# A change to a kernel

A Trainium2 kernel in raw Bass. Each change is traced through the code before it is run; then its result is given, and at the end why.

## The inputs

From the reference program:

~~~python
D_MODEL = 1024
BATCH = 1
SEQ = 256
DEPTH = 2
HEAD_DIM = 64
SWA_Q_HEADS = 8
SWA_KV_HEADS = 2
SWA_G = SWA_Q_HEADS // SWA_KV_HEADS
DSA_Q_HEADS = 8
DSA_KV_HEADS = 1
DSA_G = DSA_Q_HEADS // DSA_KV_HEADS
IDX_HEADS = 8
IDX_DIM = 32
TOPK_MAX = 256
WINDOW = 128
BLOCK = 128
ROPE_THETA = 10000.0
PLE_DIM = 256
MIX_WIDTH = (SWA_Q_HEADS + DSA_Q_HEADS) * HEAD_DIM
D_FF = -(-(8 * D_MODEL) // (3 * 256)) * 256
DN_ALPHA = (2 * DEPTH) ** 0.25
DN_BETA = (8 * DEPTH) ** -0.25
LN_EPS = 1e-5
NEG = -1e30
IN_SIZES = (SWA_Q_HEADS * HEAD_DIM, SWA_KV_HEADS * HEAD_DIM, SWA_KV_HEADS * HEAD_DIM,
            DSA_Q_HEADS * HEAD_DIM, DSA_KV_HEADS * HEAD_DIM, DSA_KV_HEADS * HEAD_DIM,
            IDX_HEADS * IDX_DIM, IDX_DIM, IDX_HEADS)
IN_COLS = sum(IN_SIZES)
MEM_LEN = 256
MLA_HEADS = 8
MLA_NOPE = 64
MLA_ROPE = 32
MLA_V = 64
MLA_Q_RANK = 384
MLA_KV_RANK = 256
ROPE_BASE = 10000.0
NSA_HEADS = 8
NSA_KV_HEADS = 2
NSA_GROUP = NSA_HEADS // NSA_KV_HEADS
NSA_DH = 64
def setup_inputs(seed=0):
    out = dict(first_inputs(seed))
    for name, value in second_inputs(seed + 1).items():
        if name != "x":
            out[name + "_2"] = value
    return out
def setup_inputs(seed=0):
    import zlib
    import numpy as np
    out = dict(_drawn_inputs(seed))
    spreads = {}
    factors = {'attn_sinks': 8.0,
     'idx_k_g': 7.342,
     'idx_k_b': 8.0,
     'ln_in_g_2': 2.711,
     'ln_mem_g_2': 8.0,
     'ln_mem_b_2': 5.586,
     'mla_cq_g_2': 8.0,
     'mla_ckv_g_2': 8.0,
     'nsa_pe_k_2': 8.0,
     'nsa_w1_k_2': 3.11,
     'nsa_b1_k_2': 8.0,
     'nsa_w2_k_2': 3.294,
     'nsa_pe_v_2': 8.0,
     'nsa_b1_v_2': 8.0,
     'ffn_conv_b_2': 6.466}
    for name, (base, spread) in spreads.items():
        noise = np.random.default_rng([zlib.crc32(name.encode()), seed]).standard_normal(out[name].shape)
        drawn = base * np.exp(spread * noise) if base else spread * noise
        out[name] = __import__('jax').numpy.asarray(drawn.astype(out[name].dtype))
    for name, factor in factors.items():
        out[name] = (out[name] * factor).astype(out[name].dtype)
    return out
~~~

## The kernel

This version passes the check below. Parts that the changes do not touch are left out, as marked.

~~~python
from contextlib import ExitStack
import math
import numpy as np
import concourse.bass as bass
from concourse import mybir
F32 = mybir.dt.float32
F32R = mybir.dt.float32r
I32 = mybir.dt.int32
ALU = mybir.AluOpType
ACT = mybir.ActivationFunctionType
AX = mybir.AxisListType
P = 128
S = 256
NT = S // P
D = 1024
KD = D // P
L = 2
TC = 256
FF = 2816
FS = FF // TC
# ... lines 21 to 36 left out
NC = 15
# ... lines 38 to 41 left out
NL = 5
# ... lines 43 to 72 left out
    tiles = []
# ... lines 74 to 100 left out
            tiles.append(((2, "kv", lm, k), rows(w["xa_wkv_2"][lm])[:, :, k * TC:(k + 1) * TC]))
    for l in range(L):
        tiles.append(((1, "pp", l, 0), rows(w["w_pp"][l])))
# ... lines 104 to 114 left out
        tiles.append(((2, "w1", l, 0), rows(w["nsa_w1_k_2"][l])))
        tiles.append(((2, "w1", l, 1), rows(w["nsa_w1_v_2"][l])))
# ... lines 117 to 124 left out
def plan_extra(ti):
    extra = {}
# ... lines 127 to 155 left out
def build(nc, w, c, out):
    tiles, ti, geo = plan_tiles(w)
    extra = plan_extra(ti)
    n_tiles = len(tiles)
# ... lines 160 to 166 stand in the diff
        here = [e for e in extra if extra[e] == i]
        split_order += here + [i] if here and tiles[here[0]][0][1] == "in" else [i] + here
    rank = {i: q for q, i in enumerate(split_order)}
    load_order = []
    for i in range(n_tiles):
        load_order += [e for e in extra if extra[e] == i and tiles[e][0][1] == "in"]
        if i not in extra or tiles[i][0][1] != "in":
            load_order.append(i)
    def raw_room(i):
        return ring[seq[i] - NL] + 1 if seq[i] >= NL else 0
# ... lines 177 to 188 left out
    with ExitStack() as ctx:
        def sb(name, shape, dt=F32):
            return ctx.enter_context(nc.sbuf_tensor(name, [P] + shape, dt))
        def sem(name):
            return ctx.enter_context(nc.semaphore(name))
        with nc.sbuf_tensor("raw", [P, NL, 2048], F32) as raw:
# ... lines 195 to 197 left out
        xtok = sb("xtok", [NT, D])
        with nc.sbuf_tensor("sy", [P, 2, 2048], F32) as sy:
# ... lines 200 to 206 left out
        with nc.sbuf_tensor("r3r", [P, 4096], F32R) as r3r:
            pass
        r3 = sb("r3", [4096])
        rt = sb("rt", [2048])
        pt = sb("pt", [4, 512])
        plo = sb("plo", [512], F32R)
        with nc.sbuf_tensor("cblocks", [P, 2560], F32) as cblocks:
            pass
        rr = sb("rr", [2560], F32R)
# ... lines 216 to 240 left out
        memT = sb("memT", [KD, S])
        xraw = sb("xraw", [2048])
# ... lines 243 to 259 left out
        psw = ctx.enter_context(nc.psum_tensor("psw", [P, 4, 512], F32))
# ... lines 261 to 263 left out
        mem_turned = sem("mem_turned")
        mem_ready = sem("mem_ready")
        hi_ready = sem("hi_ready")
        lo_ready = sem("lo_ready")
        tile_done = sem("tile_done")
        ident_loaded = sem("ident_loaded")
        angles_loaded = sem("angles_loaded")
        consts_loaded = sem("consts_loaded")
        params_loaded = sem("params_loaded")
        x_loaded = [sem(f"x_loaded{t}") for t in range(NT)]
# ... lines 274 to 277 left out
        angles_ready = sem("angles_ready")
        sines_ready = sem("sines_ready")
# ... lines 280 to 283 left out
        x_ready = sem("x_ready")
        act_turned = sem("act_turned")
# ... lines 286 to 292 stand in the diff
        proj_ready = sem("proj_ready")
# ... lines 294 to 298 left out
        heads_turned = sem("heads_turned")
        heads_ready = sem("heads_ready")
# ... lines 301 to 317 left out
        mem_loaded = sem("mem_loaded")
# ... lines 319 to 358 left out
        prow = r3[:, 0:5 * P].rearrange("p (j c) -> p j c", j=5)
# ... lines 360 to 368 stand in the diff
        headT = r3[:, 0:13 * S].rearrange("p (b s) -> p b s", b=13)
# ... lines 370 to 377 stand in the diff
        def hidden(s):
# ... lines 379 to 383 left out
        ctmp = r3[:, 0:5 * S].rearrange("p (k s) -> p k s", k=5)
        mqT = r3[:, 0:H * S].rearrange("p (h s) -> p h s", h=H)
        mkT = r3[:, H * S:2 * H * S].rearrange("p (h s) -> p h s", h=H)
        nsaT = gb[:].rearrange("p a b -> p (a b)")[:, 0:6 * S].rearrange("p (b s) -> p b s", b=6)
        cT_hi = rr[:, 0:5 * S].rearrange("p (k s) -> p k s", k=5)
# ... lines 389 to 413 left out
        def tile_view(buf, i):
            return tile_flat(buf, i).rearrange("p (k c) -> p k c", k=tiles[i][1].shape[1])
        def loaded(i):
            if i in extra:
                return extra_loaded, 16 * (extra_use[i] + 1)
            return tile_loaded[seq[i] % NL], 16 * (seq[i] // NL + 1)
        def bank2(ps, b):
            return ps[:, b, :].rearrange("p (t c) -> p t c", t=2)
        def token_bank(g, t):
            return psw[:, 2 * t + g % 2, :]
        def turned_bank(t, b):
            return psa[:, 2 * t + b, :].rearrange("p (k s) -> p k s", k=4)
# ... lines 426 to 471 left out
        angle_dmas = [(inv[:], c["inv"])]
# ... lines 473 to 492 left out
        for l in range(L):
# ... lines 494 to 496 left out
            for i, kv in enumerate("kv"):
                add_param(0, b1_row(l, i), w[f"nsa_b1_{kv}_2"][l])
                add_param(0, pe_row(l, i), w[f"nsa_pe_{kv}_2"][l].rearrange("c d -> (c d)"))
# ... lines 500 to 503 left out
        n_const_dmas, n_param_dmas = len(const_dmas), len(param_dmas)
# ... lines 505 to 510 stand in the diff
                if x["place"] is gb2:
                    sp.wait_ge(x_ready, XR * (norms[(1, "1", 1)]["n"] + 1))
                elif x["n"]:
                    sp.wait_ge(x_ready, XR * max(z["n"] + 1 for z in norms.values() if z["place"] is gb and z["n"] < x["n"]))
                sp.dma_start(x["place"][:, 0, :], x["g"].partition_broadcast(P)).then_inc(gb_loaded, 16)
                sp.dma_start(x["place"][:, 1, :], x["b"].partition_broadcast(P)).then_inc(gb_loaded, 16)
            small = [(dst, src, consts_loaded) for dst, src in const_dmas]
            small += [(dst, src, params_loaded) for dst, src in param_dmas]
            for i in load_order:
                key = tiles[i][0]
                if key[1] == "xq" and key[3] == 2:
                    sp.wait_ge(pv_done, 2 * (unit0(2, key[2]) + 6))
                    for stored_half in kv_stored:
                        sp.wait_ge(stored_half, 16 * (8 + 4 * (key[2] + 1)))
                    load_gb(gb_before[i])
                elif key[1] == "xo" and key[3] == 0:
                    l = key[2]
                    mine = kv_halves[16 * l:16 * (l + 1)]
                    sp.dma_start(xkT, mine[0:8].rearrange("n p s -> p n s")).then_inc(kv_loaded, 16)
                    for t in range(NT):
                        sp.dma_start(xvt[:, t, :].rearrange("p (k c) -> p k c", k=4),
# ... lines 532 to 539 stand in the diff
                    sp.wait_ge(hid_ready, FS + 5)
                    sp.dma_start(rt[:], c["alibi"]).then_inc(alibi_loaded, 16)
                if key[1] == "pp":
                    if key[2] >= 1:
                        sp.wait_ge(x_ready, XR * (norms[(1, "1", key[2] - 1)]["n"] + 1))
                    sp.dma_start(ptok, w["p"][key[2], 0].rearrange("(t p) d -> p t d", p=P)).then_inc(p_loaded, 16)
                sp.dma_start(tile_view("raw", i), tiles[i][1]).then_inc(loaded(i)[0], 16)
                if i == 4:
                    for t in range(NT):
                        sp.dma_start(memory[:, t, :], w["mem_2"][0, t * P:(t + 1) * P, :]).then_inc(mem_loaded, 16)
# ... lines 550 to 561 stand in the diff
                    small = small[8:]
            sp.wait_ge(stored, 16 * NT)
            for stored_half in kv_stored:
                sp.wait_ge(stored_half, 16 * 8 * L)
        @block.tensor
        def _(pe):
            def take(key):
                pe.wait_ge(lo_ready, rank[ti[key]] + 1)
                return tile_view("hi", ti[key]), tile_view("lo", ti[key])
            def product(o, lh, ll, rh, rl, first, last):
                pe.matmul(o, lh, rh, start=first, stop=False)
                pe.matmul(o, lh, rl, start=False, stop=False)
                return pe.matmul(o, ll, rh, start=False, stop=last)
# ... lines 575 to 583 left out
            def token_stage(block, name, l, n, ready, head, tail, free=lambda g, t: None, before={}):
                for q, t in passes(n, head, tail):
# ... lines 586 to 589 left out
                    wh, wl = take(key)
# ... lines 591 to 593 left out
                    tok = slice(t * P, (t + 1) * P)
# ... lines 595 to 599 left out
                    if t == 1:
                        ins.then_inc(tile_done, 1)
                    elif whole:
                        ins.then_inc(part_done, 1)
            def latent_products(key, outs, ah, al):
                wh, wl = take(key)
                kt = wh.shape[1]
                for t in range(NT):
                    for k in range(kt):
                        tok = slice(t * P, (t + 1) * P)
# ... lines 610 to 612 left out
            def by_features(key, bank, ah, al, ready=None):
                wh, wl = take(key)
# ... lines 615 to 623 left out
            def norm_turns(key, t, src=xtok):
                for b in range(2):
                    pe.wait_ge(x_ready, XR * norms[key]["n"] + 2 * t + b + 1)
                    for kk in range(4):
                        k = 4 * b + kk
                        ins = pe.transpose(turned_bank(t, b)[:, kk, :], src[:, t, k * P:(k + 1) * P], ident[:])
                    ins.then_inc(mem_turned if key[1] == "mem" else act_turned, 1)
# ... lines 631 to 642 left out
                weight, piece = tile_view("raw", ti[key]), slice(half * P, (half + 1) * P)
# ... lines 644 to 709 left out
            def ffn(block, l, f0, norm_key, behind_up=lambda: None):
                def down(j, t, half):
                    g = f0 + j
                    pe.wait_ge(hid_ready, g + 1)
                    wh, wl = take((block, "d", l, j))
                    col = slice(half * 512, (half + 1) * 512)
                    hh, hl = hidden(j)
                    for kk in range(2):
                        tok = slice(kk * S + t * P, kk * S + (t + 1) * P)
# ... lines 719 to 721 left out
                for s in range(FS):
# ... lines 723 to 730 left out
                    for j in down_steps(s):
# ... lines 732 to 734 left out
                        ins.then_inc(tile_done, 1)
                for t in range(NT):
                    for half in range(2):
                        ins = down(FS - 2, t, half)
                        if t == 1 and half == 1:
                            ins.then_inc(tile_done, 1)
                        ins = down(FS - 1, t, half)
                        ins.then_inc(tile_done if t == 1 and half == 1 else part_done, 1)
            pe.wait_ge(ident_loaded, 16)
            p_turns(0, 0)
# ... lines 745 to 763 stand in the diff
                            ins = pe.transpose((psa if q < 2 else psw)[:, q % 4, j * S + t * P:j * S + (t + 1) * P],
                                               roped[:, t, b * P:(b + 1) * P], ident[:])
                    ins.then_inc(heads_turned, 1)
                def index_scores(t):
                    nk = (t + 1) * P
                    for h in range(H):
                        pr = slice(32 * (h % 4), 32 * (h % 4) + 32)
                        ins = pe.matmul(psa[:, h % 4, (h // 4) * S:(h // 4) * S + nk],
# ... lines 772 to 785 stand in the diff
                                               ident[0:n, 0:n])
                        ins.then_inc(params_turned, 1)
                    pe.wait_ge(qki_roped, NT * (l + 1))
                    head_turns(0)
                    head_turns(1)
# ... lines 791 to 793 left out
                def bank_free(g, t):
                    if g < 2:
                        pe.wait_ge(pp_ready, 4 * l + 2 * t + g + 1)
# ... lines 797 to 803 stand in the diff
                pe.wait_ge(proj_ready, 8 * (l + 1))
                for q in range(2, 8):
# ... lines 806 to 811 left out
                        pe.wait_ge(heads_ready, 8 * l + q - 3)
# ... lines 813 to 818 stand in the diff
                    lambda kind, h, t: headT[64 * (h // 4):64 * (h // 4) + 64, b0[kind] + h % 4, t * P:(t + 1) * P],
# ... lines 820 to 823 left out
                token_stage(1, "o", l, 4, (1, "mix", l), 0, 3, before={(3, 1): lambda: norm_turns((1, "1", l), 0)})
                token_stage(1, "pg", l, 4, (1, "1", l), 3, 0, before={(2, 0): lambda: norm_turns((1, "1", l), 1)})
# ... lines 826 to 833 left out
            for l in range(L):
                x_in = (2, "in", 0) if l == 0 else (2, "3", l - 1)
# ... lines 836 to 855 left out
                for q in range(5):
# ... lines 857 to 862 left out
                    for kk in range(2):
                        for t in range(NT):
                            if q < 2:
                                src = nqp[:, t, (2 * q + kk) * P:(2 * q + kk + 1) * P]
                            elif q == 2:
                                c0 = (KSL, KWN)[kk]
                                src = proj2[:, t, c0:c0 + P]
                            else:
                                src = kdup[:, t, 2 * (q - 3) + kk, :, :].rearrange("p e d -> p (e d)")
# ... lines 872 to 874 left out
                wh, wl = take((2, "ukv", l, 0))
                for t in range(NT):
                    for half in range(2):
                        for kk in range(2):
                            tok = slice(t * P, (t + 1) * P)
                            col = slice(half * 512, (half + 1) * 512)
# ... lines 881 to 897 left out
                    w1 = tile_view("raw", ti[key])
# ... lines 899 to 988 left out
        def _(act):
            nxt = [0]
            def split(i):
                act.wait_ge(*loaded(i))
                if i not in extra and hi_room(i):
                    act.wait_ge(tile_done, hi_room(i))
                nc.scalar.activation(tile_flat("hi", i), tile_flat("raw", i), ACT.Copy).then_inc(hi_ready, 1)
# ... lines 996 to 1003 left out
            def turned_hi(key, t, hi=xhi):
                for b in range(2):
                    act.wait_ge(act_turned, 4 * turn[key] + 2 * t + b + 1)
                    nc.scalar.activation(hi[:, 4 * b:4 * b + 4, t * P:(t + 1) * P], turned_bank(t, b),
                                         ACT.Copy).then_inc(act_hi, 1)
            def mixed_hi(key):
                for b in range(4):
                    act.wait_ge(act_turned, 4 * turn[key] + b + 1)
                    nc.scalar.activation(xhi[:, 2 * b:2 * b + 2, :], bank2(psa, b), ACT.Copy).then_inc(act_hi, 1)
            def evict(block, name, l, n, head, copy, before={}, behind={}):
                for q, t in passes(n, head, 0):
# ... lines 1015 to 1018 left out
                    if whole:
                        if t == 0:
                            act.wait_ge(part_done, part[(block, name, l, g)])
                        else:
                            act.wait_ge(tile_done, ti[key] + 1)
# ... lines 1024 to 1028 left out
            def around_norm(block, name, l, norm_key, by_features, extra_key):
# ... lines 1030 to 1032 left out
                turned_hi(norm_key, 0)
                serve((block, name, l, 2))
# ... lines 1035 to 1043 stand in the diff
                else:
                    act.wait_ge(kv_part, n // 2 + 1)
                if n >= 2:
                    act.wait_ge(kv_stored[n % 2], 16 * (n // 2))
                nc.scalar.activation(place, psa[:, 3, 0:TC], ACT.Copy).then_inc(kv_staged, 1)
                act.wait_ge(kv_staged, n + 1)
                act.dma_start(kv_halves[n], place).then_inc(kv_stored[n % 2], 16)
            def attention(block, l):
                first = 2 * unit0(block, l)
                count = 2 * sum(1 for x in units if x[0] == block and x[1] == l)
                for i in range(first, first + count + 3):
# ... lines 1055 to 1073 left out
                    if i - 3 >= first and i % 2 == 0:
                        kind, t = units[(i - 3) // 2][2:]
                        if kind != SLC:
                            j = mix_part(kind, t)
                            act.wait_ge(pv_done, i - 2)
                            nc.scalar.activation(xhi[:, 2 * j - 2 * t:2 * j - 2 * t + 4, t * P:(t + 1) * P],
                                                 psa[:, 2, :].rearrange("p (k s) -> p k s", k=4),
                                                 ACT.Copy).then_inc(mix_hi, 1)
                    if first <= i - 2 < first + count:
                        n = i - 2
                        for m in range(chunk0[n], chunk0[n + 1]):
                            act.wait_ge(pt_done, m + 1)
                            if m >= 4:
                                owner = max(x for x in range(len(chunk0) - 1) if chunk0[x] <= m - 4)
                                act.wait_ge(pv_done, owner + 1)
# ... lines 1089 to 1099 stand in the diff
                    for half in range(2):
                        if t and half:
                            act.wait_ge(tile_done, ti[(1, "pp", l, 0)] + 1)
                        else:
# ... lines 1104 to 1119 stand in the diff
                    nb = len(grp)
                    nc.scalar.activation(headT[:, grp[0]:grp[0] + nb, :],
                                         bank2(psa if q < 2 else psw, q % 4)[:, 0:nb, :], ACT.Copy).then_inc(heads_ready, 1)
                def rectified(t):
                    nk = (t + 1) * P
                    act.wait_ge(iscores_done, NT * l + t + 1)
                    if t == 1:
                        act.wait_ge(icomb_done, NT * l + 1)
# ... lines 1128 to 1140 stand in the diff
                        for j, n in enumerate(param_rows):
                            nc.scalar.activation(pcol[:, j, 0:n], psa[:, 2 + j // 4, (j % 4) * P:(j % 4) * P + n],
                                                 ACT.Copy)
                    heads_out(0)
                    heads_out(1)
                def proj_out(g, t):
                    c0, c1 = IN1_GROUPS[g]
# ... lines 1148 to 1157 stand in the diff
                    nc.scalar.activation(egate[:, 2 * g + t, :], token_bank(g, t), ACT.Exp,
                                         scale=-1.0).then_inc(pg_exp, 1)
                evict(1, "pg", l, 4, 3, gate_exp_out, {(1, 0): lambda: turned_hi((1, "1", l), 1)})
                for s in range(FS + 1):
                    f = FS * l + s
                    if s < FS:
# ... lines 1164 to 1166 left out
                        act.wait_ge(tile_done, ti[(1, "g", l, s)] + 1)
                        nc.scalar.activation(gact[:, f % 2, :], psw[:, 2 * (f % 2), :],
# ... lines 1169 to 1175 stand in the diff
                act.wait_ge(stored_half, 16 * 8)
            for l in range(L):
                x_in = (2, "in", 0) if l == 0 else (2, "3", l - 1)
                if l == 0:
                    turned_hi(x_in, 0)
                def latent_out():
                    for b in range(3):
                        act.wait_ge(c_turned, 3 * l + b + 1)
                        for kk in range(2 if b < 2 else 1):
                            k = 2 * b + kk
# ... lines 1186 to 1189 left out
                def proj2_out(g, t):
                    c0, c1 = IN2_GROUPS[g]
                    nc.scalar.activation(proj2[:, t, c0:c1], token_bank(g, t)[:, 0:c1 - c0],
                                         ACT.Copy).then_inc(proj2_ready, 1)
# ... lines 1194 to 1196 left out
                for j in range(2):
                    act.wait_ge(tile_done, ti[(2, "uq", l, j)] + 1)
                    nc.scalar.activation(qm[:, :, j * 384:(j + 1) * 384], psw[:, 2 * j:2 * j + 2, 0:384],
                                         ACT.Copy).then_inc(qm_ready, 1)
                    serve((2, "uq", l, j))
                for q in range(5):
                    act.wait_ge(nsa_turned, 5 * l + q + 1)
                    if q < 3:
                        nc.scalar.activation(nsaT[:, 2 * q:2 * q + 2, :], bank2(psa, q), ACT.Copy).then_inc(nsa_ready, 1)
                    else:
                        i = 2 * (q - 3)
                        nc.scalar.activation(cx[0:64, i:i + 2, :], bank2(psa, q % 4)[0:64], ACT.Copy)
                        nc.scalar.activation(cx[64:128, i:i + 2, 0:S - 1], bank2(psa, q % 4)[64:128, :, 1:S],
                                             ACT.Copy).then_inc(nsa_ready, 1)
                act.wait_ge(tile_done, ti[(2, "ukv", l, 0)] + 1)
                for t in range(NT):
                    kv = psw[:, 2 * t:2 * t + 2, :].rearrange("p b (h c) -> p (b h) c", h=4)
# ... lines 1214 to 1217 left out
                for b in range(4):
                    act.wait_ge(mla_turned, 8 * l + b + 1)
                    nc.scalar.activation(mqT[0:MD, 2 * b:2 * b + 2, :], bank2(psa, b)[0:MD], ACT.Copy).then_inc(mla_ready, 1)
                for i in range(2):
                    act.wait_ge(tile_done, ti[(2, "w1", l, i)] + 1)
# ... lines 1223 to 1279 left out
        def _(dve):
            nxt = [0]
            v = nc.vector
            def split(i):
                dve.wait_ge(hi_ready, rank[i] + 1)
                v.tensor_tensor(tile_flat("lo", i), tile_flat("raw", i), tile_flat("hi", i).bitcast(F32),
                                ALU.subtract).then_inc(lo_ready, 1)
# ... lines 1287 to 1295 left out
            def norm(key, x, t, signal=True):
                nm = norms[key]
                dve.drain()
                v.bn_aggr(meanvar[:, t, :], stats[:, t, 0:2, :])
                dve.drain()
                v.tensor_scalar(vare[:, t:t + 1], meanvar[:, t, 1:2], LN_EPS, None, ALU.add).then_inc(ln_var, 1)
                if t == 0 and "loads" in nm:
                    dve.wait_ge(gb_loaded, 32 * nm["loads"])
                v.scalar_tensor_tensor(out=x[:, t, :], in0=x[:, t, :], scalar=meanvar[:, t, 0:1],
                                       in1=nm["place"][:, 0, :], op0=ALU.subtract, op1=ALU.mult)
                scaled[0] += 1
                dve.wait_ge(ln_rstd, scaled[0])
                dve.drain()
                for half in range(2):
                    h = slice(half * 512, (half + 1) * 512)
                    ins = v.scalar_tensor_tensor(out=x[:, t, h], in0=x[:, t, h], scalar=rstd[:, t:t + 1],
                                                 in1=nm["place"][:, 1, h], op0=ALU.mult, op1=ALU.add)
                    if signal:
                        ins.then_inc(x_ready, 1)
            def half_stats(x, t):
                for half in range(2):
                    v.bn_stats(stats[:, t, half, :], x[:, t, half * 512:(half + 1) * 512])
            def turned_lo(key, t, hi=xhi, lo=xlo):
                tok = slice(t * P, (t + 1) * P)
                for b in range(2):
                    dve.wait_ge(act_hi, 4 * turn[key] + 2 * t + b + 1)
                    ks = slice(4 * b, 4 * b + 4)
                    v.tensor_tensor(lo[:, ks, tok], turned_bank(t, b), hi[:, ks, tok].bitcast(F32),
                                    ALU.subtract).then_inc(act_ready, 1)
            def mixed_lo(key):
                for b in range(4):
                    dve.wait_ge(act_hi, 4 * turn[key] + b + 1)
# ... lines 1328 to 1336 stand in the diff
                v.tensor_tensor(t1, x, bc(cos, nh), ALU.mult)
# ... lines 1338 to 1343 left out
            def attention(block, l, mask, scale, between=lambda step: None):
                first = 2 * unit0(block, l)
                count = 2 * sum(1 for x in units if x[0] == block and x[1] == l)
                for i in range(first, first + count + 3):
# ... lines 1348 to 1391 left out
                    if i - 3 >= first and i % 2 == 0:
                        kind, t = units[(i - 3) // 2][2:]
                        if kind != SLC:
                            j = mix_part(kind, t)
                            dve.wait_ge(mix_hi, mix0(block, l) + j + 1)
                            ks, tok = slice(2 * j - 2 * t, 2 * j - 2 * t + 4), slice(t * P, (t + 1) * P)
# ... lines 1398 to 1402 left out
            def residual_norm(block, name, l, norm_key, by_features, extra_key):
# ... lines 1404 to 1417 left out
                for half in range(2):
                    dve.wait_ge(tile_done, ti[(block, name, l, 2 * half + 1)] + 1)
# ... lines 1420 to 1427 left out
            def ffn_norm(block, l, norm_key, join, next_key=None, turn_key=None, early=True):
                key = (block, "d", l, FS - 1)
                def joined(t, half):
                    h = slice(half * 512, (half + 1) * 512)
                    if t and half:
                        dve.wait_ge(tile_done, ti[key] + 1)
# ... lines 1434 to 1448 left out
                if early:
                    turned_lo(turn_key, 0)
                joined(1, 1)
                norms_of(1)
                if turn_key is not None:
                    if not early:
                        turned_lo(turn_key, 0)
                    serve((block, "d", l, FS - 2))
                    serve(key)
                    turned_lo(turn_key, 1)
# ... lines 1459 to 1476 stand in the diff
                dve.drain()
                for t in range(NT):
                    v.tensor_scalar(angs[:, 0, t * 32:(t + 1) * 32], inv[:], pos_f[:, t:t + 1], None, ALU.mult)
                dve.drain()
                whole = float(np.float32(1 / (2 * math.pi)))
                magic = 1.5 * 2.0 ** 23
                c1 = 6.28125
                c2 = float(np.float32(np.round((2 * math.pi - c1) * 2 ** 20) / 2 ** 20))
                c3 = float(np.float32(2 * math.pi - c1 - c2))
                v.tensor_scalar(angs[:, 1, :], angs[:, 0, :], whole, magic, ALU.mult, ALU.add)
                v.tensor_scalar(angs[:, 2, :], angs[:, 0, :], whole, 0.25, ALU.mult, ALU.add)
                dve.drain()
                v.tensor_scalar(angs[:, 2, :], angs[:, 2, :], magic, -magic, ALU.add, ALU.add)
                v.tensor_scalar(angs[:, 1, :], angs[:, 1, :], -magic, None, ALU.add)
                dve.drain()
                for j in range(2):
                    src = angs[:, 0, :]
                    for cc in (c1, c2, c3):
                        v.scalar_tensor_tensor(out=angs[:, 4 + j, :], in0=angs[:, 1 + j, :], scalar=-cc, in1=src,
                                               op0=ALU.mult, op1=ALU.add)
                        src = angs[:, 4 + j, :]
                        dve.drain()
                v.tensor_scalar(angs[:, 5, :], angs[:, 5, :], math.pi / 2, None, ALU.add)
                dve.drain()
                v.tensor_scalar(angs[:, 4:6, :], angs[:, 4:6, :], 3.1415925, -3.1415925, ALU.min,
                                ALU.max).then_inc(angles_ready, 1)
            def tables():
                dve.wait_ge(sines_ready, 1)
                sn = angs[:, 4, :].rearrange("p (t c) -> p t c", t=NT)
                cs = angs[:, 5, :].rearrange("p (t c) -> p t c", t=NT)
                for half in range(2):
                    v.tensor_copy(cos64[:, :, 32 * half:32 * half + 32], cs)
                    v.tensor_copy(cos32[:, :, 16 * half:16 * half + 16], cs[:, :, 0:32:2])
                    v.tensor_scalar(sin64[:, :, 32 * half:32 * half + 32], sn, 2.0 * half - 1, None, ALU.mult)
# ... lines 1511 to 1528 stand in the diff
                    sc = iscore[:, t, 0:nk]
# ... lines 1530 to 1536 left out
                t1 = sy[:, 0, 0:640]
                t2 = sy[:, 0, 640:1280]
                for q in range(7):
# ... lines 1540 to 1545 stand in the diff
                        dve.drain()
                        for t in range(NT):
# ... lines 1548 to 1561 left out
                    if q == 2:
                        for t in range(NT):
# ... lines 1564 to 1566 left out
                            rope(x, cos32[:, t, :], sin32[:, t, :], a, b, [
                                (roped[:, t, 10 * P:12 * P].rearrange("p (h d) -> p h d", h=8), lambda z: z[:, 0:8, :]),
# ... lines 1569 to 1574 stand in the diff
                        dve.wait_ge(proj_ready, 8 * l + 4)
                        for t in range(NT):
# ... lines 1577 to 1633 left out
                for s in range(FS + 1):
                    f = FS * l + s
                    if s < FS:
# ... lines 1637 to 1640 left out
                        dve.wait_ge(tile_done, ti[(1, "u", l, s)] + 1)
                        dve.drain()
                        v.tensor_tensor(hidf, gact[:, f % 2, :], psw[:, 2 * (f % 2) + 1, :], ALU.mult)
                        dve.drain()
                        hh, hl = hidden(s)
                        if 2 <= s < FS - 1:
                            dve.wait_ge(tile_done, ti[(1, "d", l, s - 2)] + 1)
# ... lines 1648 to 1655 stand in the diff
                        if j < FS - 2:
                            serve((1, "d", l, j))
                    if s == 2:
                        for t in range(NT):
                            v.scalar_tensor_tensor(out=xtok[:, t, :], in0=xtok[:, t, :], scalar=ALPHA,
                                                   in1=ple[:, t, :], op0=ALU.mult, op1=ALU.add)
                def join(t, cols, ps):
                    v.tensor_tensor(xtok[:, t, cols], xtok[:, t, cols], ps, ALU.add)
# ... lines 1664 to 1667 left out
            for l in range(L):
                for k in range(8):
                    serve((2, "in", l, k))
                    if k == 3:
                        dve.wait_ge(proj2_ready, 8 * l + 4)
                        for j, (c0, n) in enumerate(((CQ, QR), (CKV, KVR))):
                            for t in range(NT):
                                src = proj2[:, t, c0:c0 + n]
# ... lines 1676 to 1681 left out
                        for j, (c0, n) in enumerate(((CQ, QR), (CKV, KVR))):
                            for t in range(NT):
                                src = proj2[:, t, c0:c0 + n]
# ... lines 1685 to 1725 left out
                for i in range(2):
                    dve.wait_ge(nsa_ready, 5 * l + 4 + i)
                    dve.drain()
                    for gr in range(2):
                        for jh in range(2):
                            src = cx[:, 2 * i + gr, :].rearrange("p (n r) -> p r n", r=16)[:, 0:16:2, jh:jh + NC]
# ... lines 1732 to 1796 left out
                for s in range(FS + 1):
                    f = FS * (L + l) + s
                    if s < FS:
# ... lines 1800 to 1821 left out
                        if 2 <= s < FS - 1:
                            dve.wait_ge(tile_done, ti[(2, "d", l, s - 2)] + 1)
                        v.tensor_copy(hh, hidf)
                        dve.drain()
                        v.tensor_tensor(hl, hidf, hh.bitcast(F32), ALU.subtract).then_inc(hid_ready, 1)
# ... lines 1827 to 1839 left out
        def _(pool):
            g = nc.gpsimd
            scaled = [0]
            def norm_scale(token_tiles=range(NT)):
                for t in token_tiles:
                    scaled[0] += 1
                    pool.wait_ge(ln_var, scaled[0])
                    g.tensor_tensor(rstd[:, t:t + 1], vare[:, t:t + 1], mhalf[:, t:t + 1],
# ... lines 1848 to 1858 stand in the diff
                for h0, h1 in ((0, H), (H, H + 2)):
# ... lines 1860 to 1915 left out
~~~

## The check

Each version is built for the chip and then run in the instruction-level simulator with its race detector on. The run must end, and the outputs must be finite and agree with the reference within bounds. A version can fail by a data race, a semaphore race, a deadlock, NaN or inf, wrong values, a read of memory that it has not written, or a refusal by the build. The simulator fills memory that was never written with NaN and refuses most reads of bytes that still belong to an earlier tile.

## Change 1, to the kernel above

~~~diff
--- before.py
+++ after.py
@@ -160,7 +160,7 @@
     ring = [i for i in range(n_tiles) if i not in extra]
     seq = {i: q for q, i in enumerate(ring)}
     extra_use = {i: e for e, i in enumerate(sorted(extra))}
-    halved = [i for i in ring if tiles[i][0][1] not in ("w1", "kv")]
+    halved = [i for i in ring if tiles[i][0][1] not in ("w1", "kv", "pp")]
     hseq = {i: q for q, i in enumerate(halved)}
     split_order = []
     for i in halved:
@@ -286,7 +286,6 @@
         act_hi = sem("act_hi")
         act_ready = sem("act_ready")
         p_turned = sem("p_turned")
-        p_hi = sem("p_hi")
         p_ready = sem("p_ready")
         pp_part = sem("pp_part")
         pp_ready = sem("pp_ready")
@@ -360,9 +359,9 @@
         angs = r3[:, 1024:1024 + 6 * NT * 32].rearrange("p (j c) -> p j c", j=6)
         iscore = r3[:, 13 * S:13 * S + NT * S].rearrange("p (t k) -> p t k", t=NT)
         dmask = r2[:, NT * 13 * P:NT * 13 * P + NT * S].rearrange("p (t k) -> p t k", t=NT)
-        memory = sy[:, 1, :].rearrange("p (t d) -> p t d", t=NT)
+        memory = xraw[:].rearrange("p (t d) -> p t d", t=NT)
         gb2 = r3[:, 0:2 * D].rearrange("p (i d) -> p i d", i=2)
-        gbm = r3[:, 2 * D:4 * D].rearrange("p (i d) -> p i d", i=2)
+        gbm = cblocks[:, 0:2 * D].rearrange("p (i d) -> p i d", i=2)
         soft = sy[:].rearrange("p b (h k) -> p b h k", h=H)
         proj1 = r1[:, 0:NT * IN1].rearrange("p (t c) -> p t c", t=NT)
         roped = r2[:, 0:NT * 13 * P].rearrange("p (t c) -> p t c", t=NT)
@@ -370,8 +369,7 @@
         relu = sy[:, 1, :].rearrange("p (h k) -> p h k", h=H)
         ple = rt[:].rearrange("p (t d) -> p t d", t=NT)
         ptok = pt[:, 0, :].rearrange("p (t d) -> p t d", t=NT)
-        pT_hi = [rr[:, 2048:2560].rearrange("p (k s) -> p k s", k=2), r3r[:, 0:512].rearrange("p (k s) -> p k s", k=2)]
-        pT_lo = [plo[:].rearrange("p (k s) -> p k s", k=2), r3r[:, 512:1024].rearrange("p (k s) -> p k s", k=2)]
+        pT = [cblocks[:, 2048:2560].rearrange("p (k s) -> p k s", k=2), r3[:, 0:512].rearrange("p (k s) -> p k s", k=2)]
         stage = [r1[:, 3584:4096].rearrange("p (b c) -> p b c", b=2), gb[:, 1, 512:1024].rearrange("p (b c) -> p b c", b=2)]
         hid_parts = [(rr[:, 512 * b:512 * b + 512], rr[:, 1024 + 512 * b:1024 + 512 * b + 512]) for b in range(2)]
         hid_parts += [(rr[:, 2048:2560], plo[:])]
@@ -505,6 +503,8 @@
         block = ctx.enter_context(nc.Block())
         @block.sync
         def _(sp):
+            for dst, src in angle_dmas:
+                sp.dma_start(dst, src).then_inc(angles_loaded, 16)
             sp.dma_start(ident[:], c["ident"]).then_inc(ident_loaded, 16)
             def load_gb(key):
                 x = norms[key]
@@ -532,8 +532,11 @@
                                      mine[8 + t:16:2].rearrange("k p c -> p k c")).then_inc(kv_loaded, 16)
                 elif i in gb_before:
                     load_gb(gb_before[i])
-                if i in extra and extra_use[i]:
-                    sp.wait_ge(tile_done, max(e for e in extra if e < i) + 1)
+                if i in extra:
+                    if extra_use[i]:
+                        sp.wait_ge(tile_done, max(e for e in extra if e < i) + 1)
+                    else:
+                        sp.wait_ge(mem_turned, 4)
                 elif i not in extra and raw_room(i):
                     sp.wait_ge(tile_done, raw_room(i))
                 if key == (1, "d", 1, FS - 1):
@@ -550,12 +553,10 @@
                     for j, vec in enumerate((w["ln_mem_g_2"], w["ln_mem_b_2"])):
                         sp.dma_start(gbm[:, j, :], vec.partition_broadcast(P)).then_inc(mem_loaded, 16)
                 if i == 0:
-                    for t in range(NT):
-                        sp.dma_start(xtok[:, t, :], w["x"][0, t * P:(t + 1) * P, :]).then_inc(x_loaded[t], 16)
+                    sp.dma_start(xtok[:, 0, :], w["x"][0, 0:P, :]).then_inc(x_loaded[0], 16)
                     load_gb((1, "in", 0))
                 if i == 1:
-                    for dst, src in angle_dmas:
-                        sp.dma_start(dst, src).then_inc(angles_loaded, 16)
+                    sp.dma_start(xtok[:, 1, :], w["x"][0, P:2 * P, :]).then_inc(x_loaded[1], 16)
                 if i >= 3:
                     for dst, src, arrived in small[0:8]:
                         sp.dma_start(dst, src).then_inc(arrived, 16)
@@ -745,19 +746,18 @@
             for l in range(L):
                 x_in = (1, "in", 0) if l == 0 else (1, "2", l - 1)
                 pe.wait_ge(p_ready, l + 1)
-                wh, wl = take((1, "pp", l, 0))
+                pe.wait_ge(*loaded(ti[(1, "pp", l, 0)]))
+                weight = tile_view("raw", ti[(1, "pp", l, 0)])
                 for t in range(NT):
-                    if t and l:
+                    if t:
                         norm_turns(x_in, 0)
                     for half in range(2):
                         for kk in range(2):
                             tok = slice(t * P, (t + 1) * P)
                             col = slice(half * 512, (half + 1) * 512)
-                            ins = product(psw[:, 2 * t + half, :], pT_hi[l][:, kk, tok], pT_lo[l][:, kk, tok],
-                                          wh[:, kk, col], wl[:, kk, col], kk == 0, kk == 1)
+                            ins = pe.matmul(psw[:, 2 * t + half, :], pT[l][:, kk, tok], weight[:, kk, col],
+                                            start=kk == 0, stop=kk == 1)
                         ins.then_inc(tile_done if t and half else pp_part, 1)
-                if l == 0:
-                    norm_turns(x_in, 0)
                 def head_turns(q):
                     for j, b in enumerate(head_groups[q]):
                         for t in range(NT):
@@ -772,14 +772,9 @@
                                         headT[pr, 10 + h // 4, t * P:(t + 1) * P], headT[pr, 12, 0:nk],
                                         start=True, stop=True)
                     ins.then_inc(iscores_done, 1)
-                def memory_turns():
+                def first_heads():
                     if l == 0:
                         pe.wait_ge(act_ready, 4 * (turn[x_in] + 1))
-                        for t in range(NT):
-                            norm_turns((2, "mem", 0), t, memory)
-                def first_heads():
-                    if l == 0:
-                        pe.wait_ge(mem_ready, 4)
                         pe.wait_ge(params_loaded, 16 * n_param_dmas)
                         for j, n in enumerate(param_rows):
                             ins = pe.transpose(psa[:, 2 + j // 4, (j % 4) * P:(j % 4) * P + n], prow[0:n, j, :],
@@ -797,7 +792,7 @@
                     else:
                         pe.wait_ge(proj_ready, 8 * l + 2 * (g - 2) + t + 1)
                 token_stage(1, "in", l, 7, x_in, 3, 0, bank_free,
-                            {(2, 0): lambda: norm_turns(x_in, 1), (4, 0): memory_turns, (5, 0): first_heads,
+                            {(2, 0): lambda: norm_turns(x_in, 1), (5, 0): first_heads,
                              (6, 0): first_scores})
                 pe.wait_ge(relu_done, NT * l + 1)
                 index_scores(1)
@@ -813,6 +808,10 @@
                     head_turns(q)
                 pe.wait_ge(heads_ready, 8 * (l + 1))
                 pe.wait_ge(relu_done, NT * (l + 1))
+                if l == 0:
+                    for t in range(NT):
+                        norm_turns((2, "mem", 0), t, memory)
+                    pe.wait_ge(mem_ready, 4)
                 b0 = {SWA: 0, DSA: 5}
                 attention(
                     1, l,
@@ -1035,9 +1034,9 @@
                 serve((block, name, l, 3))
                 if by_features:
                     turned_hi(norm_key, 1)
-            def p_high(l, bank):
+            def p_out(l, bank):
                 act.wait_ge(p_turned, l + 1)
-                nc.scalar.activation(pT_hi[l], bank2(psw, bank), ACT.Copy).then_inc(p_hi, 1)
+                nc.scalar.activation(pT[l], bank2(psw, bank), ACT.Copy).then_inc(p_ready, 1)
             def memory_store(n, place):
                 if n % 2:
                     act.wait_ge(tile_done, ti[(2, "kv", n // 16, n // 2 % 8)] + 1)
@@ -1089,11 +1088,9 @@
                             nc.scalar.activation(pt[:, m % 4, :], psa[:, m % 2, :], ACT.Copy).then_inc(pt_ready, 1)
                     if half is not None and half % 2:
                         serve((2, "kv", half // 16, half // 2 % 8))
-            p_high(0, 0)
-            split(0)
-            split(1)
-            split(2)
-            nxt[0] = 3
+            act.wait_ge(angles_ready, 1)
+            nc.scalar.activation(angs[:, 4:6, :], angs[:, 4:6, :], ACT.Sin).then_inc(sines_ready, 1)
+            p_out(0, 0)
             for l in range(L):
                 x_in = (1, "in", 0) if l == 0 else (1, "2", l - 1)
                 for t in range(NT):
@@ -1104,16 +1101,14 @@
                             act.wait_ge(pp_part, 3 * l + 2 * t + half + 1)
                         nc.scalar.activation(ple[:, t, half * 512:(half + 1) * 512], psw[:, 2 * t + half, :],
                                              ACT.Copy).then_inc(pp_ready, 1)
-                    if t == 0 and l:
+                    if t == 0:
+                        if l == 0:
+                            split(1)
+                            nxt[0] = 1
                         turned_hi(x_in, 0)
-                if l == 0:
-                    turned_hi(x_in, 0)
                 serve((1, "pp", l, 0))
                 def second_tokens():
                     turned_hi(x_in, 1)
-                    if l == 0:
-                        act.wait_ge(angles_ready, 1)
-                        nc.scalar.activation(angs[:, 4:6, :], angs[:, 4:6, :], ACT.Sin).then_inc(sines_ready, 1)
                 def heads_out(q):
                     act.wait_ge(heads_turned, 8 * l + q + 1)
                     grp = head_groups[q]
@@ -1128,13 +1123,6 @@
                     for j in range(4):
                         ins = nc.scalar.activation(relu[:, j:8:4, 0:nk], bank2(psa, j)[:, :, 0:nk], ACT.Relu)
                     ins.then_inc(relu_done, 1)
-                def memory_out():
-                    if l == 0:
-                        for t in range(NT):
-                            for b in range(2):
-                                act.wait_ge(mem_turned, 2 * t + b + 1)
-                                nc.scalar.activation(memT[:, 4 * b:4 * b + 4, t * P:(t + 1) * P], turned_bank(t, b),
-                                                     ACT.Copy).then_inc(mem_ready, 1)
                 def first_heads_out():
                     if l == 0:
                         act.wait_ge(params_turned, 1)
@@ -1148,10 +1136,16 @@
                     nc.scalar.activation(proj1[:, t, c0:c1], token_bank(g, t)[:, 0:c1 - c0],
                                          ACT.Copy).then_inc(proj_ready, 1)
                 evict(1, "in", l, 7, 3, proj_out, {(1, 0): second_tokens},
-                      {(3, 1): memory_out, (4, 1): first_heads_out, (5, 1): lambda: rectified(0)})
+                      {(4, 1): first_heads_out, (5, 1): lambda: rectified(0)})
                 rectified(1)
                 for q in range(2, 8):
                     heads_out(q)
+                if l == 0:
+                    for t in range(NT):
+                        for b in range(2):
+                            act.wait_ge(mem_turned, 2 * t + b + 1)
+                            nc.scalar.activation(memT[:, 4 * b:4 * b + 4, t * P:(t + 1) * P], turned_bank(t, b),
+                                                 ACT.Copy).then_inc(mem_ready, 1)
                 attention(1, l)
                 around_norm(1, "o", l, (1, "1", l), False, (1, "pg", l, 0))
                 def gate_exp_out(g, t):
@@ -1169,7 +1163,7 @@
                                              ACT.Silu).then_inc(gate_ready, 1)
                         serve((1, "u", l, s))
                     if s == FS - 1 and l + 1 < L:
-                        p_high(l + 1, 2 * ((l + 1) * FS % 2))
+                        p_out(l + 1, 2 * ((l + 1) * FS % 2))
                     for j in down_steps(s):
                         serve((1, "d", l, j))
             for stored_half in kv_stored:
@@ -1328,9 +1322,6 @@
                     ks = slice(2 * b, 2 * b + 2)
                     v.tensor_tensor(xlo[:, ks, :], bank2(psa, b), xhi[:, ks, :].bitcast(F32),
                                     ALU.subtract).then_inc(act_ready, 1)
-            def p_low(l, bank):
-                dve.wait_ge(p_hi, l + 1)
-                v.tensor_tensor(pT_lo[l], bank2(psw, bank), pT_hi[l].bitcast(F32), ALU.subtract).then_inc(p_ready, 1)
             def rope(x, cos, sin, t1, t2, writes):
                 nh, wd = x.shape[1], x.shape[2]
                 hw = wd // 2
@@ -1459,18 +1450,6 @@
             v.memset(mhalf[:], -0.5).then_inc(mhalf_ready, 1)
             v.memset(kct[:], 0.0)
             v.memset(vbd[:], 0.0)
-            p_low(0, 0)
-            split(0)
-            dve.wait_ge(x_loaded[0], 16)
-            half_stats(xtok, 0)
-            norm((1, "in", 0), xtok, 0)
-            split(1)
-            turned_lo((1, "in", 0), 0)
-            split(2)
-            nxt[0] = 3
-            dve.wait_ge(x_loaded[1], 16)
-            half_stats(xtok, 1)
-            norm((1, "in", 0), xtok, 1)
             def angles():
                 dve.wait_ge(angles_loaded, 16 * len(angle_dmas))
                 v.tensor_copy(pos_f[:], pos_i[:])
@@ -1511,18 +1490,28 @@
                     ins = v.tensor_scalar(sin32[:, :, 16 * half:16 * half + 16], sn[:, :, 0:32:2], 2.0 * half - 1, None,
                                           ALU.mult)
                 ins.then_inc(tables_ready, 1)
+            angles()
+            tables()
+            dve.wait_ge(x_loaded[0], 16)
+            half_stats(xtok, 0)
+            norm((1, "in", 0), xtok, 0)
+            split(1)
+            nxt[0] = 1
+            turned_lo((1, "in", 0), 0)
+            dve.wait_ge(x_loaded[1], 16)
+            half_stats(xtok, 1)
+            split(2)
+            nxt[0] = 2
+            norm((1, "in", 0), xtok, 1)
             for l in range(L):
                 serve((1, "pp", l, 0))
                 if l == 0:
                     turned_lo((1, "in", 0), 1)
-                    angles()
-                    tables()
-                    dve.wait_ge(mem_loaded, 16 * (NT + 2))
-                    for t in range(NT):
+                def memory_norm(t):
+                    if l == 0:
+                        dve.wait_ge(mem_loaded, 16 * (NT + 2))
                         half_stats(memory, t)
                         norm((2, "mem", 0), memory, t)
-                    dve.wait_ge(consts_loaded, 16 * n_const_dmas)
-                    dve.drain()
                 def index_sum(t):
                     nk = (t + 1) * P
                     dve.wait_ge(relu_done, NT * l + t + 1)
@@ -1540,6 +1529,8 @@
                     if q < 6:
                         serve((1, "in", l, q))
                     if q == 1:
+                        if l == 0:
+                            dve.wait_ge(consts_loaded, 16 * n_const_dmas)
                         dve.wait_ge(proj_ready, 8 * l + 2)
                         for t in range(NT):
                             v.bn_stats(stats[:, t, 0, :], proj1[:, t, KI:KI + 32])
@@ -1569,6 +1560,9 @@
                                 (roped[:, t, 12 * P:13 * P].rearrange("p (h d) -> p h d", h=4),
                                  lambda z: z[:, 8:9, :].broadcast_to([P, 4, 32]))]).then_inc(qki_roped, 1)
                             dve.drain()
+                        memory_norm(0)
+                    if q == 3:
+                        memory_norm(1)
                     if q == 5:
                         index_sum(0)
                     if q == 4:
@@ -1648,8 +1642,6 @@
                         v.tensor_copy(hh, hidf)
                         dve.drain()
                         v.tensor_tensor(hl, hidf, hh.bitcast(F32), ALU.subtract).then_inc(hid_ready, 1)
-                    if s == FS - 1 and l + 1 < L:
-                        p_low(l + 1, 2 * ((l + 1) * FS % 2))
                     if s == FS - 1:
                         serve((1, "u", l, s))
                     for j in down_steps(s):
@@ -1848,11 +1840,12 @@
                                     ALU.pow).then_inc(ln_rstd, 1)
             pool.wait_ge(mhalf_ready, 1)
             norm_scale()
-            norm_scale()
             pool.wait_ge(tables_ready, 1)
             for l in range(L):
                 pool.wait_ge(ki_var, l + 1)
                 g.tensor_tensor(rstd[:, 0:NT], vare[:, 0:NT], mhalf[:, 0:NT], ALU.pow).then_inc(ki_rstd, 1)
+                if l == 0:
+                    norm_scale()
                 t1 = pt[:, 1:3, :].rearrange("p a b -> p (a b)")[:, 0:640].rearrange("p (h d) -> p h d", h=10)
                 t2 = pt[:, 2:4, :].rearrange("p a b -> p (a b)")[:, 384:1024].rearrange("p (h d) -> p h d", h=10)
                 x = proj1[:, 0, QA:QA + 640].rearrange("p (h d) -> p h d", h=10)
~~~

### Trace

1. Hunks in order.
   - `halved` drops "pp"; `p_hi` is deleted.
   - `memory` moves from `sy` to `xraw`, and `gbm` from `r3` to `cblocks[:, 0:2048]`.
   - `pT_hi`/`pT_lo` become fp32 `pT`, in `cblocks[:, 2048:2560]` and `r3[:, 0:512]`.
   - SP issues the angle DMAs first, the first extra tile waits `mem_turned` 4, and the second half of x is loaded at `i == 1`.
   - PE does the pp product in plain fp32 from raw, and the memory turns move to just before block-1 attention of layer 0.
   - ACT does the sines first, `p_out` signals `p_ready`, only tile 1 is split early, and the memory output moves late.
   - DVE loses `p_low`, runs angles and tables first, splits tiles 1 and 2, and does `memory_norm` at q=2 and q=3.
   - Pool moves its second `norm_scale` behind `ki_rstd`.

2. pp operands. `pe.matmul(psw[:, 2*t+half, :], pT[l][:, kk, tok], weight[:, kk, col], ...)` takes fp32 SBUF for both operands: stationary 128 by 128, moving 128 by 512, output one 2 KiB bank. The Trainium skill limits a matmul output to one bank, and 512 fp32 fills it exactly. kk=0 starts and kk=1 stops, one group per bank. PE waits `loaded(...)` for the weight and `p_ready` l+1 for pT, which ACT raises on its own write. Legal and ordered.

3. Does losing DVE from `p_ready` expose a PSUM bank in layer 1? FS is 11, so the last layer-0 step is f=10, in banks 0 and 1. `p_out(1, 2*(11%2))` reads bank 2. PE then writes banks 0 to 3. DVE reads bank 1 for `hidf`, and formerly `p_low` followed it. `down(FS - 1, ...)` still executes `pe.wait_ge(hid_ready, g + 1)` with g=10, so PE has seen DVE past that read. The ACT read of bank 0 precedes `gate_ready` and `p_out` on ACT. Closed by `hid_ready` 11 and `p_ready` 2.

4. Raw slot of pp. The split used to be its reader; now PE is. SP refills a slot on `tile_done >= raw_room(i)`, and the last pp matmul raises `tile_done`. The refill is behind the read.

5. Split counts. Taking tile 0 as pp, ranks become 0 for tile 1 and 1 for tile 2. ACT does `split(1)` with `nxt[0] = 1`; DVE does `split(1)`, then `split(2)` with `nxt[0] = 2`. `split(2)` on DVE waits `hi_ready` 2, so could DVE hang before `norm((1,"in",0), xtok, 1)`? ACT must issue tile 2 in `serve((1,"pp",0,0))`. Before that it runs `turned_hi(x_in, 0)` and the t=1 ple copies. Those need PE's `norm_turns(x_in, 0)` (x_ready 1 and 2, from DVE norm 0, earlier) and the pp matmuls of t=1. None needs norm 1. The `serve` body is left out; it is already called with unsplit "kv" keys, so an unsplit key is accepted. With tile 2 having no earlier owner of its hi slot, a loop over free room issues it. No printed line makes a cycle.

6. Could an extra tile hang off a pp tile and lose its rank? `split_order` inserts extras only next to members of `halved`. `plan_extra` is left out; the printed lines do not show such a mapping.

7. Start order on ACT and DVE. ACT waits `angles_ready` first; DVE reaches `angles()` after memsets, needing only `angles_loaded`, and these DMAs are now first on SP. `tables()` waits `sines_ready`, which ACT raises before `p_out`. Pool's first `norm_scale` precedes `tables_ready` and serves ln_var 1 and 2, while DVE raises `tables_ready` before norm 0. No loop. `angs` at r3[1024:1408] avoids prow at 0:640.

8. Memory buffers. `xraw` holds 2048 fp32, exactly NT × D. Its later writer is the first extra load, now behind `mem_turned` 4, which follows all the transposes of `memory`. `cblocks` overlays `rr` (both 2560 words); gbm takes 0:2048 and pT[0] 2048:2560, disjoint. Later printed writers of `rr`, such as `hid_parts`, are DVE writes after the memory norm in the same program, past drains; hid_parts[2] overwrites pT[0] long after PE raised the pp `tile_done`. The DVE wait `mem_loaded >= 16 * (NT + 2)` covers both memory halves and both gbm rows.

9. Can SP's new wait starve something needed earlier? PE reaches `mem_turned` after the layer-0 "in" stage, head turns and `params_loaded`. The memory DMA is at `i == 4`, before any later ring tile. Extras of kind "in" are loaded ahead of `extra[e]`, others at their own place. A layer-0 block-1 "in" extra, or small DMAs left after the blocked load, would hang; `plan_extra` and the small-DMA count are left out, and nothing printed puts either there.

10. Shared `vare`/`rstd`. DVE raises ki_var in q=1; Pool writes rstd and raises ki_rstd; DVE ropes the index part, drains, then `memory_norm(0)` in q=2. Does Pool overwrite rstd while DVE reads it? Pool's `norm_scale` waits ln_var 3, raised after DVE drains following the ki use. DVE writes vare again only after Pool's ki read, since q=2 depends on it. ln_var 4 comes at q=3, and rstd[:, 1] is separate. Counts stay 1, 2 for "in" and 3, 4 for memory on both engines.

11. Pool now delays its rope until DVE q=3. Does DVE before q=3 need that rope? The printed lines show q=2 using `proj1` and q=4 waiting proj_ready. PE's early heads, groups 0 and 1, wait `qki_roped`, raised by DVE in q=2. PE, ACT and DVE can reach q=3 without Pool's heads. No cycle.

12. psa banks. `first_heads` uses banks 2 and 3 plus head banks; it waits `act_ready` 4, which is DVE's last read of turned banks 0 to 3. The late memory turns write banks 0 to 3 after `heads_ready` 8 and `relu_done` 2, covering ACT's head, param and relu reads. Attention waits `mem_ready` 4 after ACT's copies. x_ready values 5 to 8 for memory follow 1 to 4 for "in".

13. Constants. DVE waits `consts_loaded` at q=1, before `ki_var` and `qki_roped`; q=0 prints only a serve. A following drain is gone, but the wait itself orders DMA data.

14. No printed step fails. The riskiest new access is the extra load into `xraw` over `memory`, closed by `sp.wait_ge(mem_turned, 4)`; the remaining risk is a hang through the unseen `serve` and `plan_extra`. Forecast: it passes.

Verdict before the run: it passes the check (chance of passing: 77 in 100).

### Result

The version passed the check. It also gave the right result on a Trainium2 chip.

## Why change 1 passed

A near version failed with a data race:

~~~text
RaceCondition: Single-core race (core 0)
READ(r3) without proper synchronization with prior op WRITE(r3) which is Activation instruction #27, but this READ is only synchronized with Activation instructions through #18.
Prior Instruction I-10729 : ACT Activation wait:S[heads_turned]>=1 out=[dt.float32@r3_set+2560:[[4096, 128], [1, 512]]] in=[dt.float32@psa_set:[[2048, 128], [1, 512]], 0, 1, 0] func=ActivationFunctionType.Copy  update:S[heads_ready]++1
[cut]
~~~

From that version to this one:

~~~diff
--- before.py
+++ after.py
@@ -362,5 +362,5 @@
         memory = xraw[:].rearrange("p (t d) -> p t d", t=NT)
         gb2 = r3[:, 0:2 * D].rearrange("p (i d) -> p i d", i=2)
-        gbm = r3[:, 2 * D:4 * D].rearrange("p (i d) -> p i d", i=2)
+        gbm = cblocks[:, 0:2 * D].rearrange("p (i d) -> p i d", i=2)
         soft = sy[:].rearrange("p b (h k) -> p b h k", h=H)
         proj1 = r1[:, 0:NT * IN1].rearrange("p (t c) -> p t c", t=NT)
~~~

The change moves the memory norm from before the first head work to `memory_norm(0)` at the end of the `if q == 2` branch and `memory_norm(1)` at q == 3. So `gbm` must survive into the time when ACT fills `headT`. The line that keeps this right is `gbm = cblocks[:, 0:2 * D]...`.

In the near version `gbm` was `r3[:, 2 * D:4 * D]`, elements 2048 to 4095. `headT` is `r3[:, 0:13 * S]`, elements 0 to 3327. The message names an ACT copy waiting `heads_turned` >= 1 that writes 512 elements from 2560, which is `headT` blocks 10 and 11. These lie in the gain row, 2048 to 3071. The unsynchronized READ is likely the gain read `in1=nm["place"][:, 0, :]` in `norm`; the message does not print the reader. It is ordered only through Activation instruction #18, while the write is #27. The rule comes from the message: a read must be synchronized with the prior write to the same bytes.

In the kernel before the change the same `r3` placement was safe. DVE finished both memory norms before its q loop, and PE starts `head_turns(0)` only after `qki_roped`, which DVE raises later.

In `cblocks`, words 0 to 2047 are clear of `pT[0]` at 2048 to 2559, and the `hid_parts` writers of the aliasing `rr` are later on DVE.

The trace in hindsight. Step 8 decided it: it places `gbm` in `cblocks`, apart from `pT[0]`, with its loads covered by `mem_loaded`. It never asks what the old place would have met, namely `headT` in `r3`. The final step names `xraw` as the riskiest access, while the near run failed at `gbm`.

Step 11 is false in "The printed lines show q=2 using `proj1`": the printed `proj1` reads there stand under `if q == 1`, and the definition of the q == 2 `x` is left out.

Steps 5, 6 and 9 rested partly on left-out `serve`, `plan_extra` and the small-DMA count. The passed run settles that those waits end.

To carry over. When a norm is moved later past other stages, check its parameter buffer as well as its data against every view of the same memory filled in between; here `gbm` in `r3` met `headT`.
